# Move the float32r weight splits from GpSimd to VectorE and spread the convolution's norm and second-half taps through the value and attention phases

A Trainium2 kernel in raw Bass, reviewed for correctness before it was run.

## The reference

~~~python
import math
import jax, jax.numpy as jnp
from jax import lax
import numpy as np
D_MODEL = 1024
BATCH = 1
SEQ = 1024
DEPTH = 1
CHUNK = 64
CONV_DIM = 512
CONV_WIDTH = 31
SB_HEADS = 8
SB_HEAD_DIM = 64
SB_DIM = SB_HEADS * SB_HEAD_DIM
Q_BLOCK = 128
N_BRANCH = 2
PEER_HEADS = 8
PEER_KEY_DIM = 256
PEER_HALF = PEER_KEY_DIM // 2
N_KEYS = 128
N_EXPERTS = N_KEYS * N_KEYS
PEER_TOPK = 16
TOKEN_BLOCK = 128
LN_EPS = 1e-5
DEEPNORM_ALPHA = (2.0 * DEPTH) ** 0.25
DEEPNORM_BETA = (8.0 * DEPTH) ** -0.25
COL_CONV = 0
COL_Q = COL_CONV + 2 * CONV_DIM
COL_K = COL_Q + SB_DIM
COL_V = COL_K + SB_DIM
COL_GATE = COL_V + SB_DIM
IN_COLS = COL_GATE + N_BRANCH * D_MODEL
kernel_name = "hybrid_conv_stickbreak_peer_deepnorm"
def layer_norm(x, g, b):
    xf = x.astype(jnp.float32)
    mu = jnp.mean(xf, axis=-1, keepdims=True)
    var = jnp.mean(jnp.square(xf - mu), axis=-1, keepdims=True)
    y = (xf - mu) * lax.rsqrt(var + LN_EPS) * g.astype(jnp.float32) + b.astype(jnp.float32)
    return y.astype(x.dtype)
def conformer_conv(h_glu, w_dw, b_dw, ln_g, ln_b, w_pw2, b_pw2):
    a, gate = jnp.split(h_glu, 2, axis=-1)
    h = a * jax.nn.sigmoid(gate)
    h = lax.conv_general_dilated(
        h, w_dw[:, None, :], window_strides=(1,),
        padding=[(CONV_WIDTH - 1, 0)],
        dimension_numbers=('NWC', 'WIO', 'NWC'),
        feature_group_count=CONV_DIM) + b_dw
    h = layer_norm(h, ln_g, ln_b)
    h = jax.nn.silu(h)
    return h @ w_pw2 + b_pw2
def stick_breaking_attention(q, k, v):
    B, H, S, dh = q.shape
    nb = S // Q_BLOCK
    qb = q.reshape(B, H, nb, Q_BLOCK, dh).transpose(2, 0, 1, 3, 4)
    kf = k.astype(jnp.float32)
    vf = v.astype(jnp.float32)
    key_pos = jnp.arange(S)
    scale = 1.0 / math.sqrt(dh)
    def block(args):
        qi, i = args
        z = jnp.einsum('bhqd,bhkd->bhqk', qi.astype(jnp.float32), kf) * scale
        q_pos = i * Q_BLOCK + jnp.arange(Q_BLOCK)
        mask = key_pos[None, :] < q_pos[:, None]
        log_beta = jax.nn.log_sigmoid(z)
        log_one_minus = jnp.where(mask, jax.nn.log_sigmoid(-z), 0.0)
        suffix = lax.cumsum(log_one_minus, axis=3, reverse=True) - log_one_minus
        att = jnp.where(mask, jnp.exp(log_beta + suffix), 0.0)
        return jnp.einsum('bhqk,bhkd->bhqd', att, vf)
    out = lax.map(block, (qb, jnp.arange(nb)))
    out = out.transpose(1, 0, 3, 2, 4).reshape(B, S, H * dh)
    return out.astype(q.dtype)
def peer(x, w_q, keys_1, keys_2, expert_u, expert_v):
    B, S, D = x.shape
    xt = x.reshape(-1, TOKEN_BLOCK, D)
    k1 = keys_1.astype(jnp.float32)
    k2 = keys_2.astype(jnp.float32)
    def block(xb):
        q = (xb @ w_q).astype(jnp.float32).reshape(TOKEN_BLOCK, PEER_HEADS, 2, PEER_HALF)
        s1 = jnp.einsum('thd,hkd->thk', q[:, :, 0], k1)
        s2 = jnp.einsum('thd,hkd->thk', q[:, :, 1], k2)
        v1, i1 = lax.top_k(s1, PEER_TOPK)
        v2, i2 = lax.top_k(s2, PEER_TOPK)
        cand_s = (v1[..., :, None] + v2[..., None, :]).reshape(TOKEN_BLOCK, PEER_HEADS, PEER_TOPK * PEER_TOPK)
        cand_i = (i1[..., :, None] * N_KEYS + i2[..., None, :]).reshape(TOKEN_BLOCK, PEER_HEADS, PEER_TOPK * PEER_TOPK)
        top_s, pos = lax.top_k(cand_s, PEER_TOPK)
        idx = jnp.take_along_axis(cand_i, pos, axis=-1)
        gate = jax.nn.softmax(top_s, axis=-1)
        u = expert_u[idx]
        vv = expert_v[idx]
        act = jax.nn.gelu(jnp.einsum('td,thkd->thk', xb, u).astype(jnp.float32), approximate=False)
        return jnp.einsum('thk,thkd->td', (gate * act).astype(xb.dtype), vv)
    out = lax.map(block, xt)
    return out.reshape(B, S, D)
def setup_inputs(seed: int = 0) -> dict:
    key = jax.random.key(seed)
    ks = jax.random.split(key, 24)
    L, D = DEPTH, D_MODEL
    f32 = jnp.float32
    nrm = lambda k, shape, s: jax.random.normal(k, shape, f32) * s
    x = jax.random.normal(ks[0], (BATCH, SEQ, D), f32)
    w_in = nrm(ks[1], (L, D, IN_COLS), D ** -0.5)
    col_scale = jnp.ones((IN_COLS,), f32).at[COL_V:COL_GATE].set(DEEPNORM_BETA)
    w_in = w_in * col_scale
    b_in = nrm(ks[2], (L, IN_COLS), 0.02)
    conv_w_dw = nrm(ks[3], (L, CONV_WIDTH, CONV_DIM), CONV_WIDTH ** -0.5)
    conv_b_dw = nrm(ks[4], (L, CONV_DIM), 0.02)
    conv_ln_g = 1.0 + nrm(ks[5], (L, CONV_DIM), 0.02)
    conv_ln_b = nrm(ks[6], (L, CONV_DIM), 0.02)
    conv_w_pw2 = nrm(ks[7], (L, CONV_DIM, D), DEEPNORM_BETA * CONV_DIM ** -0.5)
    conv_b_pw2 = nrm(ks[8], (L, D), 0.02)
    sb_w_o = nrm(ks[9], (L, SB_DIM, D), DEEPNORM_BETA * SB_DIM ** -0.5)
    w_out = nrm(ks[10], (L, D, D), DEEPNORM_BETA * D ** -0.5)
    b_out = nrm(ks[11], (L, D), 0.02)
    ln1_g = 1.0 + nrm(ks[12], (L, D), 0.02)
    ln1_b = nrm(ks[13], (L, D), 0.02)
    peer_w_q = nrm(ks[14], (L, D, PEER_HEADS * PEER_KEY_DIM), D ** -0.5)
    peer_keys_1 = nrm(ks[15], (L, PEER_HEADS, N_KEYS, PEER_HALF), PEER_HALF ** -0.5)
    peer_keys_2 = nrm(ks[16], (L, PEER_HEADS, N_KEYS, PEER_HALF), PEER_HALF ** -0.5)
    peer_u = nrm(ks[17], (L, N_EXPERTS, D), D ** -0.5)
    peer_v = nrm(ks[18], (L, N_EXPERTS, D), DEEPNORM_BETA)
    ln2_g = 1.0 + nrm(ks[19], (L, D), 0.02)
    ln2_b = nrm(ks[20], (L, D), 0.02)
    return {"x": x, "w_in": w_in, "b_in": b_in,
            "conv_w_dw": conv_w_dw, "conv_b_dw": conv_b_dw,
            "conv_ln_g": conv_ln_g, "conv_ln_b": conv_ln_b,
            "conv_w_pw2": conv_w_pw2, "conv_b_pw2": conv_b_pw2,
            "sb_w_o": sb_w_o, "w_out": w_out, "b_out": b_out,
            "ln1_g": ln1_g, "ln1_b": ln1_b,
            "peer_w_q": peer_w_q, "peer_keys_1": peer_keys_1, "peer_keys_2": peer_keys_2,
            "peer_u": peer_u, "peer_v": peer_v,
            "ln2_g": ln2_g, "ln2_b": ln2_b}
def reference(x, w_in, b_in, conv_w_dw, conv_b_dw, conv_ln_g, conv_ln_b,
              conv_w_pw2, conv_b_pw2, sb_w_o, w_out, b_out, ln1_g, ln1_b,
              peer_w_q, peer_keys_1, peer_keys_2, peer_u, peer_v, ln2_g, ln2_b):
    B, S, D = x.shape
    for l in range(DEPTH):
        h = x @ w_in[l] + b_in[l]
        h_conv = h[..., COL_CONV:COL_Q]
        q = h[..., COL_Q:COL_K].reshape(B, S, SB_HEADS, SB_HEAD_DIM).transpose(0, 2, 1, 3)
        k = h[..., COL_K:COL_V].reshape(B, S, SB_HEADS, SB_HEAD_DIM).transpose(0, 2, 1, 3)
        v = h[..., COL_V:COL_GATE].reshape(B, S, SB_HEADS, SB_HEAD_DIM).transpose(0, 2, 1, 3)
        g_conv = jax.nn.sigmoid(h[..., COL_GATE:COL_GATE + D])
        g_sb = jax.nn.sigmoid(h[..., COL_GATE + D:IN_COLS])
        y_conv = conformer_conv(h_conv, conv_w_dw[l], conv_b_dw[l], conv_ln_g[l], conv_ln_b[l],
                                conv_w_pw2[l], conv_b_pw2[l])
        y_sb = stick_breaking_attention(q, k, v) @ sb_w_o[l]
        mix = (g_conv * y_conv + g_sb * y_sb) @ w_out[l] + b_out[l]
        x = layer_norm(DEEPNORM_ALPHA * x + mix, ln1_g[l], ln1_b[l])
        y_peer = peer(x, peer_w_q[l], peer_keys_1[l], peer_keys_2[l], peer_u[l], peer_v[l])
        x = layer_norm(DEEPNORM_ALPHA * x + y_peer, ln2_g[l], ln2_b[l])
    return x
_drawn_inputs = setup_inputs
def setup_inputs(seed=0):
    import zlib
    import numpy as np
    out = dict(_drawn_inputs(seed))
    spreads = {}
    factors = {'b_in': 3.204,
     'conv_b_dw': 3.484,
     'conv_ln_g': 4.199,
     'conv_ln_b': 4.323,
     'conv_b_pw2': 2.834,
     'ln2_g': 2.836,
     'ln2_b': 2.949}
    for name, (base, spread) in spreads.items():
        noise = np.random.default_rng([zlib.crc32(name.encode()), seed]).standard_normal(out[name].shape)
        drawn = base * np.exp(spread * noise) if base else spread * noise
        out[name] = __import__('jax').numpy.asarray(drawn.astype(out[name].dtype))
    for name, factor in factors.items():
        out[name] = (out[name] * factor).astype(out[name].dtype)
    return out
~~~

## The kernel before

This version passed the check below.

Parts that the change does not touch are left out, as marked.

~~~python
import math
from contextlib import ExitStack
import concourse.bass as bass
from concourse import mybir
F32 = mybir.dt.float32
F32R = mybir.dt.float32r
BF16 = mybir.dt.bfloat16
U32 = mybir.dt.uint32
ALU = mybir.AluOpType
ACT = mybir.ActivationFunctionType
AX_X = mybir.AxisListType.X
P = 128
D = 1024
S = 1024
KD = D // P
NB = S // P
HALF = 512
CONV = 512
CC = CONV // P
TAPS = 31
PAD = TAPS - 1
HEADS = 8
DH = 64
PAIRS = HEADS // 2
PH = 8
NKEY = 128
TOPK = 16
NEG = -3.0e38
EPS = 1e-5
ALPHA = 2.0 ** 0.25
RING = 8
DIAGS = 4
BLK = 4
START = 1
KB = 256
C_A, C_G, C_Q, C_K = 0, CC, 2 * CC, 3 * CC
C_GA, C_GB, C_PW = 4 * CC, 4 * CC + KD, 4 * CC + 2 * KD
C_CB = 4 * CC + 3 * KD
C_LG, C_LB = C_CB + CC, C_CB + 2 * CC
C_CW = C_CB + 3 * CC
N_COLS = C_CW + CC * TAPS
# ... lines 42 to 55 left out
UNITS = [(p, b) for p in range(PAIRS) for b in range(BLK, NB)]
NU = len(UNITS)
GROUP = 4
TURNS = NB * PH
STEPS = TOPK // 2
# ... lines 61 to 63 left out
UNIT_STEPS = 5
def width(n):
    return (NB - UNITS[n][1]) * P
def late_unit(u):
    return u // BLK, u % BLK
# ... lines 69 to 71 left out
SLABS = [(0, h) for h in range(PH)] + [(0, h) for h in range(5)] + [(1, h) for h in range(PH)]
# ... lines 73 to 87 left out
def build(nc, xT_d, x_d, w_proj_d, w_v_d, w_mix_d, w_out_d, slabs_d, uv_d, cols_d, bv_d,
          b_out_d, ln1_g_d, ln1_b_d, ln2_g_d, ln2_b_d, out_d):
    ctx = ExitStack()
    with ctx:
        def sem(name):
            return ctx.enter_context(nc.semaphore(name))
        LOW, HIGH = 96, 205
        def overlay(name, first, last, dt):
            with ExitStack() as below:
                if first:
                    below.enter_context(nc.sbuf_tensor(name + "_below", [P, first * KB], F32))
                return below.enter_context(nc.sbuf_tensor(name, [P, (last - first) * KB], dt))
# ... lines 100 to 105 left out
        ctx.enter_context(nc.sbuf_tensor("arenas", [P, HIGH * KB], F32))
# ... lines 107 to 117 left out
        kT = at(0, PAIRS, S)
        v_sb = at(16, NB, HALF)
        q_conv = at(32, 2, 16 * KB)
        qT = [at(32, PAIRS, HALF), at(48, PAIRS, HALF)]
# ... lines 122 to 128 left out
        x_lo_r = x_lo_bytes[:, :].rearrange("p (h a b) -> p h a b", a=KD, b=HALF)
        w_ring = at(128, 4, KD, P)
        w1_hi_r = w1_hi_bytes[:, :].rearrange("p (j a b) -> p j a b", a=KD, b=P)
        w1_lo_r = w_bytes[:, 4 * D:8 * D].rearrange("p (j a b) -> p j a b", a=KD, b=P)
        w_v = at(112, KD, HALF)
        wv_lo_r = w_bytes[:, 0:4 * D].rearrange("p (a b) -> p a b", b=HALF)
        wv_hi_r = w_bytes[:, 8 * D:12 * D].rearrange("p (a b) -> p a b", b=HALF)
        w_gate = at(128, 2, 2 * D)
        w_hi_r = w1_hi_bytes[:, :].rearrange("p (a b) -> p a b", b=2 * D)
        w_lo_r = w_bytes[:, 4 * D:8 * D].rearrange("p (a b) -> p a b", b=2 * D)
        w_branch = at(144, 4, D)
        def split_products(out, w_pair, x_pair, first, last):
            (w_hi, w_lo), (x_hi, x_lo) = w_pair, x_pair
            nc.tensor.matmul(out, w_hi, x_hi, start=first, stop=False)
            nc.tensor.matmul(out, w_hi, x_lo, start=False, stop=False)
            return nc.tensor.matmul(out, w_lo, x_hi, start=False, stop=last)
        conv_in_late = at(192, CC, HALF + 2 * (PAD // 2 + 1))
        conv_in = at(152, 2, HALF + 2 * (PAD // 2 + 1))
        glu_gate = at(144, 2, S)
        conv_sq = [at(152, CC, HALF), at(136, CC, HALF)]
        rstd_row = [at(126, HALF), at(124, HALF)]
        mean_w = at(200.5, P)
        bv_row = at(201, HALF)
        one_row = at(203, P)
        rest = at(176, 2, HALF)
        att = at(180, 2, 2, HALF)
        stick = at(188, 2, HALF)
        att_kq = at(152, 4, HALF)
        starts = at(201, HALF)
        gate_sb = at(112, KD, HALF)
# ... lines 159 to 172 left out
        rest_late = at(60, 2, S)
        kq_late = at(72, 2, NB, P)
        xT_late = at(0, KD, HALF)
        w_mix_late = [at(60, 3 * D), at(48, 3 * D)]
# ... lines 177 to 194 left out
        def small(name, shape, dt=F32):
            return ctx.enter_context(nc.sbuf_tensor(name, [P] + shape, dt))
# ... lines 197 to 218 left out
        ps = ctx.enter_context(nc.psum_tensor("ps", [P, 8, HALF], F32))
# ... lines 220 to 229 left out
        conv_step = sem("conv_step")
        conv_done = sem("conv_done")
        pad_ready = sem("pad_ready")
        consts = sem("consts")
        pool_step = sem("pool_step")
        mean_done = sem("mean_done")
        centred = sem("centred")
        squared = sem("squared")
        var_done = sem("var_done")
        std_done = sem("std_done")
        rstd_done = sem("rstd_done")
        normed = sem("normed")
        swish_done = sem("swish_done")
        z_done = sem("z_done")
# ... lines 244 to 251 left out
        av_done = sem("av_done")
        out_read = sem("out_read")
        wgate_in = [sem(f"wgate_in{j}") for j in range(2)]
        wbranch_in = [sem(f"wbranch_in{j}") for j in range(4)]
        gates_done = sem("gates_done")
        x_rounded = sem("x_rounded")
        x_split = sem("x_split")
        w1_rounded = sem("w1_rounded")
        w1_split = sem("w1_split")
        wv_rounded = sem("wv_rounded")
        wv_split = sem("wv_split")
        w_rounded = sem("w_rounded")
        w_split = sem("w_split")
        branch_done = sem("branch_done")
        sigs_ready = sem("sigs_ready")
# ... lines 267 to 328 left out
        TOPK_STEPS = 19
        def row_of(pb):
            return ((pb + BLK) % NB) * P
        @block.sync
        def _(sp_eng):
            sp_eng.dma_start(w_ring[:, 0, :, :].rearrange("p a b -> p (a b)"), w_proj_d[0, :, :]).then_inc(w_in[0], 16)
            for k in range(KD):
                sp_eng.dma_start(xT[:, :, k, :], xT_d[:, k, :, :]).then_inc(xT_in[k], 16)
            sp_eng.dma_start(cols[:, :], cols_d).then_inc(cols_in, 16)
            for j in range(1, 4):
                sp_eng.dma_start(w_ring[:, j, :, :].rearrange("p a b -> p (a b)"), w_proj_d[j, :, :]).then_inc(w_in[j], 16)
            sp_eng.dma_start(w_v, w_v_d).then_inc(wv_in, 16)
            sp_eng.dma_start(bv_row[0:1, :], bv_d).then_inc(bv_in, 16)
            with sp_eng.Fori(1, 4) as it:
                for j in range(4):
                    sp_eng.wait_ge(proj_done, (it - 1) * 4 + j + 1)
                    sp_eng.dma_start(w_ring[:, j, :, :].rearrange("p a b -> p (a b)"),
                                     w_proj_d[it * 4 + j, :, :]).then_inc(w_in[j], 16)
            def load_gate(m):
                sp_eng.dma_start(w_gate[:, m % 2, :], w_mix_d[m, :, 0:2 * D]).then_inc(wgate_in[m % 2], 16)
            def load_branch(m):
                sp_eng.dma_start(w_branch[:, m % 4, :], w_mix_d[m, :, 2 * D:3 * D]).then_inc(wbranch_in[m % 4], 16)
            sp_eng.wait_ge(proj_done, 4 * CC)
            load_gate(0)
            sp_eng.wait_ge(v_done, NB)
            load_branch(0)
            load_branch(1)
            sp_eng.wait_ge(var_done, 2)
            load_gate(1)
            for m in range(2, KD):
                sp_eng.wait_ge(gates_done, 2 * m - 2)
                load_gate(m)
            sp_eng.wait_ge(gates_done, 2 * KD)
            sp_eng.dma_start(w_out_early[0], w_out_d[:, 0:CC, :]).then_inc(wout_in[0], 16)
            sp_eng.wait_ge(av_done, NU)
            load_branch(2)
            load_branch(3)
            sp_eng.dma_start(w_out_early[1], w_out_d[:, CC:KD, :]).then_inc(wout_in[1], 16)
            sp_eng.dma_start(b_out_bc[0], b_out_d.partition_broadcast(P)).then_inc(rows_in, 16)
            for m in range(4, KD):
                sp_eng.wait_ge(branch_done, m - 3)
                load_branch(m)
            sp_eng.wait_ge(conv_done, 2 * CC)
            sp_eng.dma_start(x_in[0], x_d[row_of(0):row_of(0) + P, :]).then_inc(x_loaded, 16)
            sp_eng.wait_ge(branch_done, KD)
            sp_eng.dma_start(ln1_g_bc[0], ln1_g_d.partition_broadcast(P)).then_inc(rows_in, 16)
            sp_eng.dma_start(ln1_b_bc[0], ln1_b_d.partition_broadcast(P)).then_inc(rows_in, 16)
            def load_slab(i):
                c, h = SLABS[i]
                if i > 0:
                    sp_eng.wait_ge(score_psum, i)
                sp_eng.dma_start(slab[c], slabs_d[h, :, :]).then_inc(slab_in, 16)
# ... lines 381 to 439 left out
            for i in range(16, len(SLABS)):
                load_slab(i)
            for pb in range(BLK, NB):
                store_out(pb)
            sp_eng.wait_ge(stored, 16 * NB)
        @block.gpsimd
        def _(pool):
            for s in psum_read + expert_used + [idx_ready, idx_copied]:
                pool.sem_inc(s, START)
            for j in range(2):
                pool.memset(conv_in[:, j, HALF:HALF + PAD], 0.0).then_inc(pad_ready, 1)
            pool.memset(mean_w, 1.0 / CONV).then_inc(consts, 1)
            pool.memset(one_row[0:1, :], 1.0).then_inc(consts, 1)
            pool.memset(zeros[:, :], 0.0).then_inc(consts, 1)
            pool.memset(ident, 0.0).then_inc(pool_step, 1)
            pool.memset(swap, 0.0).then_inc(pool_step, 1)
            pool.memset(ident64, 0.0).then_inc(pool_step, 1)
            pool.iota(iota_i[:, :], pattern=[[1, TOPK]], base=0, channel_multiplier=0).then_inc(consts, 1)
            def ones_where(tile, n, base):
                return pool.affine_select(out=tile, in_=tile, compare_op=ALU.not_equal, fill=1.0, base=base,
                                          pattern=[[-1, n]], channel_multiplier=1)
            pool.wait_ge(pool_step, 3)
            ones_where(ident, P, 0).then_inc(consts, 1)
            ones_where(swap, P, P // 2).then_inc(pool_step, 1)
            ones_where(ident64, P // 2, 0).then_inc(pool_step, 1)
            pool.wait_ge(pool_step, 5)
            ones_where(swap, P, -P // 2).then_inc(consts, 1)
            ones_where(ident64, P // 2, -P // 2).then_inc(consts, 1)
            for j in range(4):
                pool.wait_ge(w1_rounded, j + 1)
                nc.gpsimd.tensor_tensor(w1_lo_r[:, j, :, :], w_ring[:, j, :, :], w1_hi_r[:, j, :, :].bitcast(F32),
                                        ALU.subtract).then_inc(w1_split, 1)
            with pool.Fori(1, CC) as it:
                for j in range(4):
                    wait_alone(pool, w1_rounded, it * 4 + j + 1, consts)
                    nc.gpsimd.tensor_tensor(w1_lo_r[:, j, :, :], w_ring[:, j, :, :], w1_hi_r[:, j, :, :].bitcast(F32),
                                            ALU.subtract).then_inc(w1_split, 1)
            for k in range(KD):
                pool.wait_ge(wv_rounded, k + 1)
                nc.gpsimd.tensor_tensor(wv_lo_r[:, k, :], w_v[:, k, :], wv_hi_r[:, k, :].bitcast(F32),
                                        ALU.subtract).then_inc(wv_split, 1)
            def split_gates(m):
                for g in range(2):
                    gs = slice(g * D, (g + 1) * D)
                    pool.wait_ge(w_rounded, m * 2 + g + 1)
                    nc.gpsimd.tensor_tensor(w_lo_r[:, m % 2, gs], w_gate[:, m % 2, gs], w_hi_r[:, m % 2, gs].bitcast(F32),
                                            ALU.subtract).then_inc(w_split, 1)
            split_gates(0)
            pool.wait_ge(v_done, NB)
            pool.memset(starts[:, P:HALF], 0.0).then_inc(starts_ready, 1)
            pool.tensor_copy(starts[:, 0:P], ident).then_inc(starts_ready, 1)
            for k in range(2):
                pool.memset(stick[:, k, 0:1], 0.0).then_inc(stick_zero, 1)
            for m in range(1, KD):
                split_gates(m)
            with pool.Fori(0, TURNS) as t:
                wait_alone(pool, idx_ready, START + t + 1, consts)
                for s in range(TOPK):
                    if s % RING == 0:
                        pool.tensor_copy(idx_now[:, s:s + RING],
                                         idx_f[:, s:s + RING]).then_inc(idx_copied, 1)
                        wait_alone(pool, idx_copied, START + t * 2 + (s // RING + 1), consts)
                    wait_alone(pool, expert_used[s % RING], START + t * 2 + s // RING, consts)
                    pool.indirect_dma_start(
                        out=ring[:, s % RING, :], out_offset=None, in_=uv_d,
                        in_offset=bass.IndirectOffsetOnAxis(ap=idx_now[:, s:s + 1], axis=0),
                    ).then_inc(gathered[s % RING], 16)
        @block.tensor
        def _(pe):
            pe.wait_ge(consts, 7)
            with pe.Fori(0, 4) as it:
                for j in range(4):
                    pe.wait_ge(w1_split, it * 4 + j + 1)
                    pe.wait_ge(psum_read[j], START + it)
                    for k in range(KD):
                        if j == 0:
                            pe.wait_ge(x_split, k + 1)
                        for h in range(2):
                            last = split_products(ps[:, 2 * j + h, :], (w1_hi_r[:, j, k, :], w1_lo_r[:, j, k, :]),
                                                  (x_hi_r[:, 1 - h, k, :], x_lo_r[:, 1 - h, k, :]), k == 0, k == KD - 1)
                    last.then_inc(proj_done, 1)
            pe.wait_ge(wv_in, 16)
            pe.wait_ge(bv_in, 16)
            def value_block(b):
                j = b % 4
                if b >= 4:
                    pe.wait_ge(psum_read[j], START + 5)
                nc.tensor.matmul(ps[:, j, :], one_row[0:1, :], bv_row[0:1, :], start=True, stop=False)
                for k in range(KD):
                    if b == 0:
                        pe.wait_ge(wv_split, k + 1)
                    h, ts = 1 - b // 4, slice((b % 4) * P, (b % 4 + 1) * P)
                    last = split_products(ps[:, j, :], (x_hi_r[:, h, k, ts], x_lo_r[:, h, k, ts]),
                                          (wv_hi_r[:, k, :], wv_lo_r[:, k, :]), False, k == KD - 1)
                last.then_inc(v_done, 1)
            for j in range(4):
                pe.wait_ge(psum_read[j], START + CC)
            def conv_mean(h, bank):
                for c in range(CC):
                    last = nc.tensor.matmul(ps[:, bank, :], mean_w, conv_h[h][:, c, :], start=(c == 0), stop=(c == CC - 1))
                last.then_inc(mean_done, 1)
            def conv_var(h, bank):
                for c in range(CC):
                    pe.wait_ge(squared, CC * (1 - h) + c + 1)
                    last = nc.tensor.matmul(ps[:, bank, :], mean_w, conv_sq[h][:, c, :], start=(c == 0), stop=(c == CC - 1))
                last.then_inc(var_done, 1)
            for b in range(NB):
                value_block(b)
            pe.wait_ge(conv_done, 2 * CC)
            conv_mean(1, 4)
            conv_mean(0, 5)
            for j in range(4):
                pe.wait_ge(psum_read[j], START + 6)
            def scores_of(n):
                p, b = UNITS[n]
                w = width(n)
                if n >= 1:
                    pe.wait_ge(beta_done, 2 * n)
                for hd in range(2):
                    r = slice(hd * DH, (hd + 1) * DH)
                    last = nc.tensor.matmul(ps[:, hd, 0:w], qT[1][r, p, (b - BLK) * P:(b - BLK + 1) * P],
                                            kT[r, p, b * P:S], start=True, stop=True, skip_group_check=True)
# ... lines 562 to 566 left out
                    if n >= 1:
                        pe.wait_ge(att_kq_done, 2 * n - 1 + hd)
                    for m in range(w // P):
                        last = nc.tensor.transpose(ps[:, 2 + hd, m * P:(m + 1) * P],
                                                   att[:, n % 2, hd, m * P:(m + 1) * P], ident)
                    last.then_inc(turned, 1)
            def values_of(n):
                p, b = UNITS[n]
                pe.wait_ge(att_kq_done, 2 * n + 2)
                if b == BLK and p >= 2:
                    pe.wait_ge(out_read, p - 1)
                for m in range(NB - b):
                    for hd in range(2):
                        r = slice(hd * DH, (hd + 1) * DH)
                        last = nc.tensor.matmul(ps[r, 4 + p % 2, (b - BLK) * P:(b - BLK + 1) * P],
                                                v_sb[:, b + m, p * P + hd * DH:p * P + (hd + 1) * DH],
                                                att_kq[:, 2 * (n % 2) + hd, m * P:(m + 1) * P],
                                                start=(m == 0), stop=(b + m == NB - 1), skip_group_check=True)
                last.then_inc(av_done, 1)
            def gate_group(n):
                m, g = n // 2, n % 2
                pe.wait_ge(w_split, n + 1)
                if n >= 2:
                    pe.wait_ge(sigs_ready, n - 1)
                for k in range(KD):
                    ws = slice(g * D + k * P, g * D + (k + 1) * P)
                    last = split_products(ps[:, 6 + g, :], (w_hi_r[:, m % 2, ws], w_lo_r[:, m % 2, ws]),
                                          (x_hi_r[:, 0, k, :], x_lo_r[:, 0, k, :]), k == 0, k == KD - 1)
                last.then_inc(gates_done, 1)
            scores_of(0)
            gate_group(0)
            conv_var(1, 2)
            conv_var(0, 3)
            pe.wait_ge(std_done, 2)
            for n in range(NU):
                if n >= 1:
                    gate_group(n)
                turn_weights(n)
                if n + 1 < NU:
                    scores_of(n + 1)
                if n >= 1:
                    values_of(n - 1)
            values_of(NU - 1)
            pe.wait_ge(swish_done, 2 * CC)
            pe.wait_ge(out_read, PAIRS)
            for m in range(KD):
                pe.wait_ge(wbranch_in[m % 4], (m // 4 + 1) * 16)
# ... lines 614 to 690 left out
            def experts(t, g):
                lo, hi = slice(0, DH), slice(DH, P)
                e, o = 2 * g, 2 * g + 1
                pe.wait_ge(diag_ready, t * TOPK + o + 1)
                for h in range(2):
                    cs = slice(D + h * HALF, D + (h + 1) * HALF)
                    for s, rows, out_rows, bank in ((e, lo, lo, h), (e, hi, hi, h), (o, lo, hi, 2 + h), (o, hi, lo, 2 + h)):
                        last = nc.tensor.matmul(ps[out_rows, bank, :], diag[rows, s % DIAGS, :], ring[rows, s % RING, cs],
# ... lines 699 to 773 left out
            def beside(t, g):
                G = t * STEPS + g
# ... lines 776 to 828 left out
            for t in range(TURNS):
                for g in range(STEPS):
# ... lines 831 to 841 left out
                    experts(t, g)
            merge(NB - 1)
        @block.scalar
        def _(act):
            def round_w1(j):
                nc.scalar.activation(w1_hi_r[:, j, :, :], w_ring[:, j, :, :], ACT.Copy).then_inc(w1_rounded, 1)
            act.wait_ge(w_in[0], 16)
            round_w1(0)
# ... lines 850 to 858 left out
            act.wait_ge(qb_ready, 1)
            def next_w1(it, j):
                if it < 3:
                    act.wait_ge(w_in[j], it * 16 + 32)
                    round_w1(j)
            def gate_out(c):
# ... lines 865 to 867 left out
                nc.scalar.activation(glu_gate[:, c % 2, :], ps_flat[:, (4 * (c % 2) + 2) * HALF:(4 * (c % 2) + 4) * HALF],
                                     ACT.Sigmoid, bias=cols[:, C_G + c:C_G + c + 1]).then_inc(psum_read[2 * (c % 2) + 1], 1)
            for it in range(2):
                next_w1(it, 0)
                gate_out(2 * it)
                next_w1(it, 1)
                next_w1(it, 2)
                gate_out(2 * it + 1)
                next_w1(it, 3)
            for c in range(CC):
                act.wait_ge(proj_done, 2 * CC + c + 1)
# ... lines 879 to 881 left out
            act.wait_ge(wv_in, 16)
            act.wait_ge(conv_done, CC)
            for k in range(KD):
                nc.scalar.activation(wv_hi_r[:, k, :], w_v[:, k, :], ACT.Copy).then_inc(wv_rounded, 1)
            for c in range(CC):
                act.wait_ge(proj_done, 3 * CC + c + 1)
                nc.scalar.activation(kT[:, c, :], ps_flat[:, 2 * c * HALF:(2 * c + 2) * HALF], ACT.Identity,
                                     bias=cols[:, C_K + c:C_K + c + 1]).then_inc(psum_read[c], 1)
            def round_w(m):
                act.wait_ge(wgate_in[m % 2], (m // 2 + 1) * 16)
                for g in range(2):
                    nc.scalar.activation(w_hi_r[:, m % 2, g * D:(g + 1) * D], w_gate[:, m % 2, g * D:(g + 1) * D],
                                         ACT.Copy).then_inc(w_rounded, 1)
            def conv_squares(h):
                for c in range(CC):
                    act.wait_ge(centred, CC * (1 - h) + c + 1)
                    nc.scalar.activation(conv_sq[h][:, c, :], conv_h[h][:, c, :], ACT.Square).then_inc(squared, 1)
            def conv_std(h, bank):
                act.wait_ge(var_done, 2 - h)
                nc.scalar.activation(rstd_row[h], ps[:, bank, :], ACT.Sqrt, bias=eps_col[:, :]).then_inc(std_done, 1)
            def conv_swish(h):
                for c in range(CC):
                    act.wait_ge(normed, CC * (1 - h) + c + 1)
                    nc.scalar.activation(conv_h[h][:, c, :], conv_h[h][:, c, :], ACT.Silu, bias=cols[:, C_LB + c:C_LB + c + 1],
                                         scale=cols[:, C_LG + c:C_LG + c + 1]).then_inc(swish_done, 1)
            def value_out(b):
                act.wait_ge(v_done, b + 1)
                nc.scalar.activation(v_sb[:, b, :], ps[:, b % 4, :], ACT.Copy).then_inc(psum_read[b % 4], 1)
            round_w(0)
            for b in range(NB):
                value_out(b)
            conv_squares(1)
            conv_squares(0)
            def stick_sigmoids(n, hd):
                w = width(n)
                z = ps[:, hd, 0:w]
                act.wait_ge(z_done, 2 * n + hd + 1)
                if n >= 1:
                    act.wait_ge(stick_done, 2 * n - 1 + hd)
                nc.scalar.activation(rest[:, hd, 0:w], z, ACT.Sigmoid, scale=-1.0).then_inc(rest_done, 1)
                if n >= 2:
                    act.wait_ge(turned, 2 * (n - 2) + hd + 1)
# ... lines 924 to 931 left out
            def evacuate(p):
                act.wait_ge(av_done, BLK * p + BLK)
                nc.scalar.activation(qT[1][:, p, :], ps[:, 4 + p % 2, :], ACT.Copy).then_inc(out_read, 1)
            def gate_sigmoid(n):
                m, g = n // 2, n % 2
                act.wait_ge(gates_done, n + 1)
                out = mixT[0][:, :, m, :] if g == 0 else gate_sb[:, m, :].rearrange("p (b t) -> p b t", t=P)
                b = m + C_GA + g * KD
                nc.scalar.activation(out, ps[:, 6 + g, :].rearrange("p (b t) -> p b t", t=P), ACT.Sigmoid,
                                     bias=cols[:, b:b + 1]).then_inc(sigs_ready, 1)
            for hd in range(2):
                stick_sigmoids(0, hd)
            conv_std(1, 2)
            conv_std(0, 3)
            round_w(1)
            for n in range(NU):
                gate_sigmoid(n)
                if n == 4:
                    conv_swish(1)
                    conv_swish(0)
                for hd in range(2):
                    weights_out(n, hd)
                for hd in range(2):
                    if n + 1 < NU:
                        stick_sigmoids(n + 1, hd)
                if n % 2 == 1 and n // 2 + 2 < KD:
                    round_w(n // 2 + 2)
                if n % BLK == 1 and n > BLK:
                    evacuate(n // BLK - 1)
# ... lines 961 to 980 left out
            def score_out(i):
# ... lines 982 to 984 left out
                if c == 1:
                    act.wait_ge(x1_ready, NB)
                if j0 == 0:
                    r = c * BLK * PH + h
# ... lines 989 to 1021 left out
            def stick_tanh(u, hd):
                _, b = late_unit(u)
                w = (NB - b) * P
                i = 2 * u + hd
                act.wait_ge(z_late, i + 1)
# ... lines 1027 to 1037 left out
            def stick_kq(u, hd, g):
                _, b = late_unit(u)
                i = 2 * u + hd
                n = min(4, NB - b - 4 * g) * P
                act.wait_ge(turned_late, 2 * i + g + 1)
                if u >= 1:
# ... lines 1044 to 1061 left out
            def beside(t, g):
                G = t * STEPS + g
# ... lines 1064 to 1110 left out
            for t in range(TURNS):
# ... lines 1112 to 1127 left out
                    if t < 3 and g == STEPS - 1:
                        std1(t + 1)
                assert steps.n == TOPK
            odd_out(NB - 1)
            finish_std(NB - 1)
        @block.vector
        def _(dve):
            nc.vector.memset(eps_col[:, :], EPS).then_inc(eps_ready, 1)
            nc.vector.memset(half_col[:, :], 0.5).then_inc(eps_ready, 1)
            for k in range(KD):
                dve.wait_ge(x_rounded, k + 1)
                nc.vector.tensor_tensor(x_lo_r[:, :, k, :], xT[:, :, k, :], x_hi_r[:, :, k, :].bitcast(F32),
                                        ALU.subtract).then_inc(x_split, 1)
            dve.wait_ge(cols_in, 16)
            nc.vector.tensor_scalar(half_bias[:, :], cols[:, C_GA:C_GA + 2 * KD], 0.5, None, ALU.mult)
            dve.wait_ge(pad_ready, 2)
            def conv_tap(steps, c, h, k):
                tap = c * TAPS + C_CW + k
                src = conv_in[:, c % 2, :] if h == 1 else conv_in_late[:, c, :]
                src = src[:, PAD - k:PAD - k + HALF]
                out = conv_h[h][:, c, :]
                if k == 0:
                    ins = nc.vector.tensor_scalar(out, src, cols[:, tap:tap + 1], cols[:, C_CB + c:C_CB + c + 1],
                                                  ALU.mult, ALU.add)
                else:
                    ins = nc.vector.scalar_tensor_tensor(out=out, in0=src, scalar=cols[:, tap:tap + 1], in1=out,
                                                         op0=ALU.mult, op1=ALU.add)
                if k < TAPS - 1:
                    steps.link(ins)
                else:
                    ins.then_inc(conv_done, 1)
            def glu(c):
                a0, j = 4 * (c % 2) * HALF, 2 * (c % 2)
                dve.wait_ge(proj_done, 2 * c + 1)
                dve.wait_ge(psum_read[j + 1], START + c // 2 + 1)
                if c >= 2:
                    dve.wait_ge(conv_done, c - 1)
                bias = cols[:, C_A + c:C_A + c + 1]
                gate = glu_gate[:, c % 2, :]
                nc.vector.scalar_tensor_tensor(out=conv_in[:, c % 2, 0:HALF], in0=ps_flat[:, a0 + HALF:a0 + 2 * HALF],
                                               scalar=bias, in1=gate[:, HALF:S], op0=ALU.add, op1=ALU.mult)
                nc.vector.scalar_tensor_tensor(out=conv_in_late[:, c, 0:HALF + PAD], in0=ps_flat[:, a0:a0 + HALF + PAD],
                                               scalar=bias, in1=gate[:, 0:HALF + PAD], op0=ALU.add,
                                               op1=ALU.mult).then_inc(psum_read[j], 1)
                dve.wait_ge(psum_read[j], START + c // 2 + 1)
            taps_done = Steps(dve, conv_step)
            glu(0)
            for c in range(CC):
                for k in range(TAPS):
                    conv_tap(taps_done, c, 1, k)
                    if c == 0 and k == TAPS - 1:
                        glu(1)
                    if c in (1, 2) and k == TAPS // 2:
                        glu(c + 1)
            for c in range(CC):
                for k in range(TAPS):
                    conv_tap(taps_done, c, 0, k)
            def conv_centre(h, bank):
                dve.wait_ge(mean_done, 2 - h)
                for c in range(CC):
                    nc.vector.tensor_tensor(conv_h[h][:, c, :], conv_h[h][:, c, :], ps[:, bank, :],
                                            ALU.subtract).then_inc(centred, 1)
            def conv_scale(h):
                dve.wait_ge(std_done, 2 - h)
                nc.vector.reciprocal(rstd_row[h], rstd_row[h]).then_inc(rstd_done, 1)
                dve.wait_ge(rstd_done, 2 - h)
                dve.wait_ge(centred, CC * (2 - h))
                for c in range(CC):
                    nc.vector.tensor_tensor(conv_h[h][:, c, :], conv_h[h][:, c, :], rstd_row[h], ALU.mult).then_inc(normed, 1)
            dve.wait_ge(conv_done, 2 * CC)
            conv_centre(1, 4)
            conv_centre(0, 5)
            def break_stick(n, hd):
                w = width(n)
                dve.wait_ge(rest_done, 2 * n + hd + 1)
                nc.vector.tensor_tensor_scan(stick[:, hd, 1:w], rest[:, hd, 0:w - 1], starts[:, 0:w - 1], 0.0,
                                             ALU.mult, ALU.add).then_inc(stick_done, 1)
                dve.wait_ge(stick_done, 2 * n + hd + 1)
                dve.wait_ge(beta_done, 2 * n + hd + 1)
                nc.vector.tensor_tensor(att[:, n % 2, hd, 0:w], att[:, n % 2, hd, 0:w], stick[:, hd, 0:w],
                                        ALU.mult).then_inc(att_done, 1)
            dve.wait_ge(starts_ready, 2)
            dve.wait_ge(stick_zero, 2)
            for n in range(NU):
                for hd in range(2):
                    break_stick(n, hd)
                if n in (1, 2):
                    conv_scale(2 - n)
            assert taps_done.n == 2 * CC * PAD
            def mix(m):
                bank = 2 * (m % 3)
                gate_a = mixT[0][:, :, m, :]
                gate_b = gate_sb[:, m, :].rearrange("p (b t) -> p b t", t=P)
                dve.wait_ge(sigs_ready, 2 * m + 2)
                dve.wait_ge(branch_done, m + 1)
                nc.vector.scalar_tensor_tensor(out=gate_a, in0=ps[:, bank, :].rearrange("p (b t) -> p b t", t=P),
                                               scalar=cols[:, m + C_PW:m + C_PW + 1], in1=gate_a, op0=ALU.add, op1=ALU.mult)
# ... lines 1225 to 1230 left out
            def layer_norm(tile, steps, var_ready, std_ready, turn, g_bc, b_bc, out):
# ... lines 1232 to 1236 left out
                steps.link(nc.vector.reciprocal(rstd[:, :], std[:, :]))
                steps.link(nc.vector.tensor_scalar(tile, tile, mv[:, 0:1], rstd[:, 0:1], ALU.subtract, ALU.mult))
                steps.link(nc.vector.tensor_tensor(tile, tile, g_bc, ALU.mult))
                return nc.vector.tensor_tensor(out, tile, b_bc, ALU.add)
            def x1_block(pb):
# ... lines 1242 to 1253 left out
                assert steps.n == 5
            dve.wait_ge(consts, 7)
            nc.vector.tensor_copy(iota16[:, :], iota_i[:, :]).then_inc(iota_ready, 1)
            dve.wait_ge(iota_ready, 1)
# ... lines 1258 to 1267 left out
            def topk_pairs(steps, r):
# ... lines 1269 to 1276 left out
                steps.link(nc.vector.max_index(pos[:, 8:16], g1, cf))
                nc.vector.tensor_scalar(soft, top_s[:, :], top_s[:, 0:1], None, ALU.subtract).then_inc(shifted, 1)
            def expert_index(steps, r):
                nc.vector.tensor_scalar(top_i[:, 0, :], top_i[:, 0, :], 7, None, ALU.logical_shift_left)
# ... lines 1281 to 1320 left out
            def late_stick(u, hd):
                _, b = late_unit(u)
                w = (NB - b) * P
                i = 2 * u + hd
                dve.wait_ge(rest_late_done, i + 1)
# ... lines 1326 to 1343 left out
            def beside(t, g):
                G = t * STEPS + g
# ... lines 1346 to 1396 left out
def kernel(x, w_in, b_in, conv_w_dw, conv_b_dw, conv_ln_g, conv_ln_b, conv_w_pw2, conv_b_pw2, sb_w_o,
# ... lines 1398 to 1437 left out
    for name, a in data.items():
        a = np.ascontiguousarray(a)
        arrays[f"{name}_dram"] = a
        aps.append(nc.dram_tensor(f"{name}_dram", a.shape, mybir.dt.from_np(a.dtype), kind="ExternalInput").ap())
    out = nc.dram_tensor("out_dram", (S, D), F32, kind="ExternalOutput").ap()
# ... lines 1443 to 1446 left out
~~~

## The change

The low-part subtractions for the projection, value and gate weights move from GpSimd to VectorE, placed between convolution taps. The `h = 1` half of the convolution has its mean, variance, scale and swish run among the value blocks. The `h = 0` half's statistics, and the taps of its last channel chunk, run inside the attention unit loop, so VectorE, ScalarE and TensorE spend less time waiting on one another. `conv_sq[0]` and both rows of `rstd_row` get new addresses; the regions that `conv_sq[0]` and `rstd_row[1]` used are now live at those times.

~~~diff
--- before.py
+++ after.py
@@ -144,10 +144,10 @@
             return nc.tensor.matmul(out, w_lo, x_hi, start=False, stop=last)
         conv_in_late = at(192, CC, HALF + 2 * (PAD // 2 + 1))
         conv_in = at(152, 2, HALF + 2 * (PAD // 2 + 1))
         glu_gate = at(144, 2, S)
-        conv_sq = [at(152, CC, HALF), at(136, CC, HALF)]
-        rstd_row = [at(126, HALF), at(124, HALF)]
+        conv_sq = [at(192, CC, HALF), at(136, CC, HALF)]
+        rstd_row = [at(192, HALF), at(104, HALF)]
         mean_w = at(200.5, P)
         bv_row = at(201, HALF)
         one_row = at(203, P)
         rest = at(176, 2, HALF)
@@ -349,13 +349,13 @@
             def load_branch(m):
                 sp_eng.dma_start(w_branch[:, m % 4, :], w_mix_d[m, :, 2 * D:3 * D]).then_inc(wbranch_in[m % 4], 16)
             sp_eng.wait_ge(proj_done, 4 * CC)
             load_gate(0)
+            sp_eng.wait_ge(var_done, 1)
+            load_gate(1)
             sp_eng.wait_ge(v_done, NB)
             load_branch(0)
             load_branch(1)
-            sp_eng.wait_ge(var_done, 2)
-            load_gate(1)
             for m in range(2, KD):
                 sp_eng.wait_ge(gates_done, 2 * m - 2)
                 load_gate(m)
             sp_eng.wait_ge(gates_done, 2 * KD)
@@ -367,9 +367,9 @@
             sp_eng.dma_start(b_out_bc[0], b_out_d.partition_broadcast(P)).then_inc(rows_in, 16)
             for m in range(4, KD):
                 sp_eng.wait_ge(branch_done, m - 3)
                 load_branch(m)
-            sp_eng.wait_ge(conv_done, 2 * CC)
+            sp_eng.wait_ge(normed, 2 * CC)
             sp_eng.dma_start(x_in[0], x_d[row_of(0):row_of(0) + P, :]).then_inc(x_loaded, 16)
             sp_eng.wait_ge(branch_done, KD)
             sp_eng.dma_start(ln1_g_bc[0], ln1_g_d.partition_broadcast(P)).then_inc(rows_in, 16)
             sp_eng.dma_start(ln1_b_bc[0], ln1_b_d.partition_broadcast(P)).then_inc(rows_in, 16)
@@ -464,35 +464,13 @@
             ones_where(ident64, P // 2, 0).then_inc(pool_step, 1)
             pool.wait_ge(pool_step, 5)
             ones_where(swap, P, -P // 2).then_inc(consts, 1)
             ones_where(ident64, P // 2, -P // 2).then_inc(consts, 1)
-            for j in range(4):
-                pool.wait_ge(w1_rounded, j + 1)
-                nc.gpsimd.tensor_tensor(w1_lo_r[:, j, :, :], w_ring[:, j, :, :], w1_hi_r[:, j, :, :].bitcast(F32),
-                                        ALU.subtract).then_inc(w1_split, 1)
-            with pool.Fori(1, CC) as it:
-                for j in range(4):
-                    wait_alone(pool, w1_rounded, it * 4 + j + 1, consts)
-                    nc.gpsimd.tensor_tensor(w1_lo_r[:, j, :, :], w_ring[:, j, :, :], w1_hi_r[:, j, :, :].bitcast(F32),
-                                            ALU.subtract).then_inc(w1_split, 1)
-            for k in range(KD):
-                pool.wait_ge(wv_rounded, k + 1)
-                nc.gpsimd.tensor_tensor(wv_lo_r[:, k, :], w_v[:, k, :], wv_hi_r[:, k, :].bitcast(F32),
-                                        ALU.subtract).then_inc(wv_split, 1)
-            def split_gates(m):
-                for g in range(2):
-                    gs = slice(g * D, (g + 1) * D)
-                    pool.wait_ge(w_rounded, m * 2 + g + 1)
-                    nc.gpsimd.tensor_tensor(w_lo_r[:, m % 2, gs], w_gate[:, m % 2, gs], w_hi_r[:, m % 2, gs].bitcast(F32),
-                                            ALU.subtract).then_inc(w_split, 1)
-            split_gates(0)
             pool.wait_ge(v_done, NB)
             pool.memset(starts[:, P:HALF], 0.0).then_inc(starts_ready, 1)
             pool.tensor_copy(starts[:, 0:P], ident).then_inc(starts_ready, 1)
             for k in range(2):
                 pool.memset(stick[:, k, 0:1], 0.0).then_inc(stick_zero, 1)
-            for m in range(1, KD):
-                split_gates(m)
             with pool.Fori(0, TURNS) as t:
                 wait_alone(pool, idx_ready, START + t + 1, consts)
                 for s in range(TOPK):
                     if s % RING == 0:
@@ -542,13 +520,19 @@
                 for c in range(CC):
                     pe.wait_ge(squared, CC * (1 - h) + c + 1)
                     last = nc.tensor.matmul(ps[:, bank, :], mean_w, conv_sq[h][:, c, :], start=(c == 0), stop=(c == CC - 1))
                 last.then_inc(var_done, 1)
-            for b in range(NB):
+            value_block(0)
+            pe.wait_ge(conv_done, CC)
+            conv_mean(1, 4)
+            value_block(1)
+            value_block(2)
+            value_block(3)
+            conv_var(1, 5)
+            for b in range(4, NB):
                 value_block(b)
-            pe.wait_ge(conv_done, 2 * CC)
-            conv_mean(1, 4)
-            conv_mean(0, 5)
+            pe.wait_ge(centred, CC)
+            pe.wait_ge(std_done, 1)
             for j in range(4):
                 pe.wait_ge(psum_read[j], START + 6)
             def scores_of(n):
                 p, b = UNITS[n]
@@ -572,8 +556,10 @@
                     last.then_inc(turned, 1)
             def values_of(n):
                 p, b = UNITS[n]
                 pe.wait_ge(att_kq_done, 2 * n + 2)
+                if n == 3 * BLK:
+                    pe.wait_ge(std_done, 2)
                 if b == BLK and p >= 2:
                     pe.wait_ge(out_read, p - 1)
                 for m in range(NB - b):
                     for hd in range(2):
@@ -593,15 +579,17 @@
                     last = split_products(ps[:, 6 + g, :], (w_hi_r[:, m % 2, ws], w_lo_r[:, m % 2, ws]),
                                           (x_hi_r[:, 0, k, :], x_lo_r[:, 0, k, :]), k == 0, k == KD - 1)
                 last.then_inc(gates_done, 1)
             scores_of(0)
-            gate_group(0)
-            conv_var(1, 2)
-            conv_var(0, 3)
-            pe.wait_ge(std_done, 2)
             for n in range(NU):
-                if n >= 1:
-                    gate_group(n)
+                gate_group(n)
+                if n == 10:
+                    pe.wait_ge(conv_done, 2 * CC)
+                    pe.wait_ge(out_read, 2)
+                    conv_mean(0, 5)
+                if n == 11:
+                    pe.wait_ge(centred, 2 * CC)
+                    conv_var(0, 5)
                 turn_weights(n)
                 if n + 1 < NU:
                     scores_of(n + 1)
                 if n >= 1:
@@ -907,12 +895,20 @@
             def value_out(b):
                 act.wait_ge(v_done, b + 1)
                 nc.scalar.activation(v_sb[:, b, :], ps[:, b % 4, :], ACT.Copy).then_inc(psum_read[b % 4], 1)
             round_w(0)
-            for b in range(NB):
-                value_out(b)
+            value_out(0)
+            value_out(1)
             conv_squares(1)
-            conv_squares(0)
+            value_out(2)
+            value_out(3)
+            conv_std(1, 5)
+            value_out(4)
+            round_w(1)
+            value_out(5)
+            conv_swish(1)
+            value_out(6)
+            value_out(7)
             def stick_sigmoids(n, hd):
                 w = width(n)
                 z = ps[:, hd, 0:w]
                 act.wait_ge(z_done, 2 * n + hd + 1)
@@ -940,15 +936,15 @@
                 nc.scalar.activation(out, ps[:, 6 + g, :].rearrange("p (b t) -> p b t", t=P), ACT.Sigmoid,
                                      bias=cols[:, b:b + 1]).then_inc(sigs_ready, 1)
             for hd in range(2):
                 stick_sigmoids(0, hd)
-            conv_std(1, 2)
-            conv_std(0, 3)
-            round_w(1)
             for n in range(NU):
                 gate_sigmoid(n)
-                if n == 4:
-                    conv_swish(1)
+                if n == 11:
+                    conv_squares(0)
+                if n == 12:
+                    conv_std(0, 5)
+                if n == 14:
                     conv_swish(0)
                 for hd in range(2):
                     weights_out(n, hd)
                 for hd in range(2):
@@ -1133,12 +1129,20 @@
         @block.vector
         def _(dve):
             nc.vector.memset(eps_col[:, :], EPS).then_inc(eps_ready, 1)
             nc.vector.memset(half_col[:, :], 0.5).then_inc(eps_ready, 1)
+            def split_w1(i):
+                j = i % 4
+                dve.wait_ge(w1_rounded, i + 1)
+                nc.vector.tensor_tensor(w1_lo_r[:, j, :, :], w_ring[:, j, :, :], w1_hi_r[:, j, :, :].bitcast(F32),
+                                        ALU.subtract).then_inc(w1_split, 1)
+            split_w1(0)
             for k in range(KD):
                 dve.wait_ge(x_rounded, k + 1)
                 nc.vector.tensor_tensor(x_lo_r[:, :, k, :], xT[:, :, k, :], x_hi_r[:, :, k, :].bitcast(F32),
                                         ALU.subtract).then_inc(x_split, 1)
+            for i in range(1, 4):
+                split_w1(i)
             dve.wait_ge(cols_in, 16)
             nc.vector.tensor_scalar(half_bias[:, :], cols[:, C_GA:C_GA + 2 * KD], 0.5, None, ALU.mult)
             dve.wait_ge(pad_ready, 2)
             def conv_tap(steps, c, h, k):
@@ -1173,17 +1177,34 @@
             taps_done = Steps(dve, conv_step)
             glu(0)
             for c in range(CC):
                 for k in range(TAPS):
+                    i = c * TAPS + k
+                    if i % 13 == 4 and i // 13 < 8:
+                        split_w1(4 + i // 13)
                     conv_tap(taps_done, c, 1, k)
                     if c == 0 and k == TAPS - 1:
                         glu(1)
                     if c in (1, 2) and k == TAPS // 2:
                         glu(c + 1)
-            for c in range(CC):
-                for k in range(TAPS):
-                    conv_tap(taps_done, c, 0, k)
+            for k in range(TAPS):
+                if k % 8 == 0:
+                    split_w1(12 + k // 8)
+                conv_tap(taps_done, 0, 0, k)
+            for k in range(KD):
+                dve.wait_ge(wv_rounded, k + 1)
+                nc.vector.tensor_tensor(wv_lo_r[:, k, :], w_v[:, k, :], wv_hi_r[:, k, :].bitcast(F32),
+                                        ALU.subtract).then_inc(wv_split, 1)
+            for k in range(TAPS):
+                conv_tap(taps_done, 1, 0, k)
+            def split_gates(m):
+                for g in range(2):
+                    gs = slice(g * D, (g + 1) * D)
+                    dve.wait_ge(w_rounded, m * 2 + g + 1)
+                    nc.vector.tensor_tensor(w_lo_r[:, m % 2, gs], w_gate[:, m % 2, gs], w_hi_r[:, m % 2, gs].bitcast(F32),
+                                            ALU.subtract).then_inc(w_split, 1)
             def conv_centre(h, bank):
+                dve.wait_ge(conv_done, CC * (2 - h))
                 dve.wait_ge(mean_done, 2 - h)
                 for c in range(CC):
                     nc.vector.tensor_tensor(conv_h[h][:, c, :], conv_h[h][:, c, :], ps[:, bank, :],
                                             ALU.subtract).then_inc(centred, 1)
@@ -1193,11 +1214,15 @@
                 dve.wait_ge(rstd_done, 2 - h)
                 dve.wait_ge(centred, CC * (2 - h))
                 for c in range(CC):
                     nc.vector.tensor_tensor(conv_h[h][:, c, :], conv_h[h][:, c, :], rstd_row[h], ALU.mult).then_inc(normed, 1)
-            dve.wait_ge(conv_done, 2 * CC)
-            conv_centre(1, 4)
-            conv_centre(0, 5)
+            for k in range(TAPS):
+                conv_tap(taps_done, 2, 0, k)
+                if k == 8:
+                    conv_centre(1, 4)
+            split_gates(0)
+            conv_scale(1)
+            split_gates(1)
             def break_stick(n, hd):
                 w = width(n)
                 dve.wait_ge(rest_done, 2 * n + hd + 1)
                 nc.vector.tensor_tensor_scan(stick[:, hd, 1:w], rest[:, hd, 0:w - 1], starts[:, 0:w - 1], 0.0,
@@ -1210,10 +1235,16 @@
             dve.wait_ge(stick_zero, 2)
             for n in range(NU):
                 for hd in range(2):
                     break_stick(n, hd)
-                if n in (1, 2):
-                    conv_scale(2 - n)
+                    for k in range(4 * n + 2 * hd, min(4 * n + 2 * hd + 2, TAPS)):
+                        conv_tap(taps_done, 3, 0, k)
+                if n % 2 == 0 and 2 <= n <= 12:
+                    split_gates(n // 2 + 1)
+                if n == 10:
+                    conv_centre(0, 5)
+                if n == 13:
+                    conv_scale(0)
             assert taps_done.n == 2 * CC * PAD
             def mix(m):
                 bank = 2 * (m % 3)
                 gate_a = mixT[0][:, :, m, :]
~~~

## The check

The check is the build for the chip, then a run in the instruction-level simulator with its race detector on. The run must end, and the outputs must be finite and agree with the reference within bounds. The ways it can end:

A. it passes
B. a data race: two accesses to the same memory (SBUF, PSUM or DRAM) that nothing orders, a PSUM bank conflict among them
C. a semaphore race: a wait that different increments can meet, or an increment or clear that is not ordered with a wait and can change what the wait sees
D. deadlock or hang: instructions wait on each other for ever, whether the build finds the cycle, the simulator stops, or the run times out
E. NaN or inf turns up in an output or on the way
F. wrong values: finite, but they differ from the reference by more than the check allows
G. a read of memory that was never written or still holds another tile's data, or an access out of bounds
H. the build refuses the kernel: no space, an operand or instruction that the hardware rules do not allow, or a check of the builder such as low-precision accumulation
I. the chip stops the program with an error

## The review, before the run

**Layout.** Some allocation lines are left out, so addresses are inferred.
- `w_v` at 112 and `w_ring`/`w_gate` at 128 match `w_bytes` offsets 0 and 4*D. So `w_bytes` is [112,160) KiB, and the low parts are subtracted in place.
- Two 32 KiB x buffers and the 16 KiB `w1_hi_bytes` must then share [64,112) and [160,192).
- The natural fit is x at [64,96) and [160,192), with `w1_hi_bytes` at [96,112). Then `w_hi_r[:, 0]` is [96,104) and `w_hi_r[:, 1]` is [104,112).

**Least trusted: `rstd_row[1] = at(104, HALF)`.** It covers [104,106), the start of `w_hi_r[:, 1, 0:D]`.
- ScalarE runs `conv_std(1, 5)`, `value_out(4)`, `round_w(1)`, `value_out(5)`, `conv_swish(1)`.
- VectorE runs the `conv_tap(taps_done, 2, 0, k)` loop, `split_gates(0)`, `conv_scale(1)`, `split_gates(1)`.
- `conv_scale(1)` reads and writes `rstd_row[1]` with the reciprocal, then reads it in four multiplies.
- `round_w(1)` writes the same bytes after only `wgate_in[1] >= 16`. That DMA waits for `var_done >= 1`, which TensorE raises before `conv_std(1, 5)` has run.
- The `v_done >= 5` wait in `value_out(4)` also carries nothing from `conv_scale`. The first ScalarE wait on `normed` is in `conv_swish(1)`, after `round_w(1)`.
- So nothing orders the two engines. The Trainium skill's architecture overview says engines run in parallel unless a semaphore joins them.
- The likely timing is also bad: after `conv_centre(1, 4)` VectorE still has 22 taps and two gate splits before `conv_scale(1)`. ScalarE needs a few activations and one load. The rounded weights would probably land on the standard deviations first, and the reciprocal would then damage the weights.
- The old rows at 124 and 126 lay in `gate_sb` chunks 6 and 7, far from `round_w(1)`.
- The one escape is a layout with `w1_hi_bytes` at [64,80). Then 104 would be a dead x half, and `gate_sigmoid(0)` follows `conv_swish(1)`.

**Other buffers, found safe.**
- `conv_sq[1]` [136,144) is the odd gate buffer; `load_gate(1)` waits for `var_done >= 1`.
- `conv_sq[0]` [192,200) reuses `conv_in_late`. Squares wait for `centred`, and `conv_centre(0, 5)` waits for `conv_done` 8.
- `rstd_row[0]` overlaps `conv_sq[0]`, but `conv_std(0, 5)` waits for `var_done` 2. The `x_in[0]` load now waits for `normed` 8.
- `mean_w` [200.5,201) stays clear of `starts` [201,203).
- `wv_hi_r` over `glu_gate`/`conv_in` still waits for `conv_done` CC.

**PSUM.**
- Banks 4 and 5 are free after `psum_read` START+CC.
- Before attention, TensorE waits for `centred` 4 and `std_done` 1.
- `conv_mean(0, 5)` waits for `out_read` 2, so pair 1 has left bank 5. Pair 2 uses bank 4.
- `values_of(12)` waits for `std_done` 2 before pair 3 reuses bank 5.

**Counts and cycles.**
- `split_w1` covers 0, 1–3, 4–11 (tap indices 4, 17, …, 95) and 12–15 (k = 0, 8, 16, 24): 16 in order. `glu(2)` and `glu(3)` need splits 5 and 7, both issued earlier.
- `split_gates` covers 0, 1, then 2–7 at even n = 2…12. Group 2m needs the split made at unit 2m−2, fed by `round_w(m)` at unit 2m−3 and `gates_done` 2m−2. No cycle.
- Chunk 3's taps are 0–30, finishing at n = 7, before the wait at n = 10. Links total 8 × 30 = 240, matching the assertion.
- Unit 10: mean, then centre. Unit 11: squares and variance. Unit 12: std. Unit 13: scale. Unit 14: swish. Each wait is met by earlier work.
- SP waits for `var_done` 1 before `v_done`; the chain to it needs no later SP load.

**Rules and numerics.** VectorE already wrote a float32r difference for `x_lo_r`, so the moved subtractions are legal, and the arithmetic is unchanged.

Every other suspicion closes. The missing `normed` wait before `round_w(1)` does not, unless the hidden layout is unusual.

Chances: A 0.17, B 0.72, C 0.02, D 0.03, E 0.01, F 0.03, G 0.01, H 0.01, I 0.00.
Forecast: B

## The result

The version failed with a data race.

~~~text
RaceCondition: Single-core race (core 0)
WRITE(w1_hi_bytes) without proper synchronization with prior op WRITE(arena_high) which is DVE instruction #267, but this WRITE is only synchronized with DVE instructions through #242.
Prior Instruction I-15097 : DVE Reciprocal wait:S[std_done]>=1 out=[dt.float32@arena_high_set+2048:[[27904, 128], [1, 512]]] in=[dt.float32@arena_high_set+2048:[[27904, 128], [1, 512]]]  update:S[rstd_done]++1
Current Instruction I-8203 : ACT Activation wait:S[wgate_in1]>=16 out=[dt.float32r@w1_hi_bytes_set+2048:[[4096, 128], [1, 1024]]] in=[dt.float32@arena_high_set+10240:[[27904, 128], [1, 1024]], 0, 1, 0] func=ActivationFunctionType.Copy  update:S[w_rounded]++1
~~~

## The repair

A later version passed the same check. Against the failing version:

~~~diff
--- before.py
+++ after.py
@@ -897,21 +897,21 @@
                 nc.scalar.activation(v_sb[:, b, :], ps[:, b % 4, :], ACT.Copy).then_inc(psum_read[b % 4], 1)
             round_w(0)
             value_out(0)
             value_out(1)
             conv_squares(1)
             value_out(2)
             value_out(3)
             conv_std(1, 5)
             value_out(4)
-            round_w(1)
             value_out(5)
             conv_swish(1)
+            round_w(1)
             value_out(6)
             value_out(7)
             def stick_sigmoids(n, hd):
                 w = width(n)
                 z = ps[:, hd, 0:w]
                 act.wait_ge(z_done, 2 * n + hd + 1)
                 if n >= 1:
                     act.wait_ge(stick_done, 2 * n - 1 + hd)
                 nc.scalar.activation(rest[:, hd, 0:w], z, ACT.Sigmoid, scale=-1.0).then_inc(rest_done, 1)
~~~

## Why

**The fault.** The change sets `rstd_row = [at(192, HALF), at(104, HALF)]`, so `rstd_row[1]` occupies [104,106) KiB. The message confirms the layout behind it:
- A row of `arena_high` has 27904 = 109 × 256 elements, which matches `LOW, HIGH = 96, 205`. The prior output at element offset 2048 is therefore at 96 + 8 = 104 KiB.
- The current output is at offset 2048 of `w1_hi_bytes`, whose row has 4096 elements (16 KiB). That is the start of `w_hi_r[:, 1, :]`, and 1024 columns make it the g = 0 write of `round_w(1)`. Its input at offset 10240 is 136 KiB, slot 1 of `w_gate`.
- The detector reports that the two outputs overlap. That alone does not fix the start of `w1_hi_bytes`, but it agrees with the inferred [96,112), in which slot 1 of `w_hi_r` starts at 104.

**The missing order.** ScalarE runs `conv_std(1, 5)`, `value_out(4)`, `round_w(1)`, `value_out(5)`, `conv_swish(1)`. VectorE uses the same row in `conv_scale(1)`: the reciprocal, then four multiplies. `round_w(1)` waits only for `wgate_in[1]`. That semaphore says that the DMA into `w_gate` has landed; it says nothing about `conv_scale(1)`, which uses bytes of the destination `w_hi_r` as `rstd_row[1]`. ScalarE's first wait on `normed` is in `conv_swish(1)`, which comes later.

**The instruction numbers.** They can be counted if only VectorE's compute instructions count:
- 2 memsets, `split_w1(0)`, 8 x splits, 3 more w1 splits and `half_bias` make 15.
- Four `glu` calls of 2 make 23. The 124 `h = 1` taps and 8 splits among them make 155.
- Chunk 0's 31 `h = 0` taps with 4 splits make 190. Eight `wv` splits make 198, and chunk 1's 31 taps make 229.
- Chunk 2's taps 0–8 make 238, and `conv_centre(1, 4)` ends at 242.

ScalarE's last knowledge of VectorE is the fourth `centred` increment, awaited in `conv_squares(1)`: this is the "through #242". Chunk 2's taps 9–30 (22) and `split_gates(0)` (2) come next, so the reciprocal is #267, as printed. Twenty-five instructions lie beyond what ScalarE has waited for.

**The repair.** It moves one line, `round_w(1)`, to just after `conv_swish(1)`.
- `conv_swish(1)` waits for `normed` up to 4. The fourth multiply raises that count, and it is the last use of `rstd_row[1]`. Both `round_w(1)` writes then follow the reciprocal and all its readers.
- This cures the fault by real order; it does not merely quiet the detector.
- It adds no cycle. On VectorE, `conv_scale(1)` comes before `split_gates(1)`, the first waiter on this rounding. `split_gates(0)` needs only `round_w(0)`, which ScalarE has already issued.

**What has no part in it.** The moved `split_w1` and `wv` splits, `rstd_row[0]`, both `conv_sq` addresses, the PSUM bank choices and the `normed` wait before `x_in[0]` are all kept in the version that passed. The early `load_gate(1)` also stays: it writes [136,144) and does not touch the row. The taps and `split_gates(0)` placed before `conv_scale(1)` only lengthen the unordered stretch.

**Not settled.** The run stopped at the detector, so no output shows whether values would have been wrong. Moving `rstd_row[1]` to some other free address might also have worked (not run).

## On a chip

It could do harm on a chip too. The Trainium skill's architecture overview says that engines run in parallel, are joined only by semaphores, and that unsynchronised access to the same memory is a real hazard. By the code, the rounded gate weights could replace the standard deviations or their reciprocals before the four multiplies read them, or the reciprocal could overwrite the weights; no chip run is shown.

## The review in hindsight

The review named the fault, its lines and the letter. The deciding step was to place `at(104, HALF)` in slot 1 of `w_hi_r` and then ask which semaphore `round_w(1)` waits on. It found only `wgate_in[1] >= 16` and noted that "The first ScalarE wait on `normed` is in `conv_swish(1)`, after `round_w(1)`". The repair turns on exactly that order.

Its count of "22 taps and two gate splits before `conv_scale(1)`" accounts for the distance from #242 to #267 in the message. The inferred place of `w1_hi_bytes`, [96,112), agrees with the offsets and the reported overlap.

One guess is not borne out. "The rounded weights would probably land on the standard deviations first" was a timing estimate, and the message lists the reciprocal as the prior operation and the rounding as the current one. The verdict did not rest on it, since the lack of order is a race either way.

## What to carry to other kernels

When scratch memory is moved to a new address, list every other view of those bytes and find, for each pair of engines or DMAs that touch them, the wait that separates the last use under one view from the first write under the other. A wait that shows an instruction's input has arrived does not by itself show that its destination is free. Where a later instruction on the writing engine already waits for the old uses to finish, moving the write behind it can be a cure; check then that none of those uses waits, directly or through another engine, for the write.
